# A change to a kernel

A Trainium2 kernel in raw Bass. Each change is traced through the code before it is run; then its result is given, and at the end why.

## The inputs

From the reference program:

~~~python
D_MODEL = 1024
BATCH = 1
SEQ = 256
DEPTH = 2
N_A_LAYERS = DEPTH // 2
N_B_LAYERS = DEPTH - N_A_LAYERS
FOX_HEADS = 16
FOX_HEAD_DIM = D_MODEL // FOX_HEADS
FOX_WIDTH = FOX_HEADS * FOX_HEAD_DIM
FOX_IN_COLS = 3 * FOX_WIDTH + FOX_HEADS
MLA_HEADS = 8
QK_NOPE_DIM = 128
QK_ROPE_DIM = 64
V_HEAD_DIM = 128
Q_LORA_RANK = 384
KV_LORA_RANK = 256
ROPE_BASE = 10000.0
D_FF = 4 * D_MODEL
Q_BLOCK = 128
EPS = 1e-6
N_MIXERS = 2
GLA_HEADS = 4
GLA_KEY_DIM = D_MODEL // 2
GLA_VAL_DIM = D_MODEL
GLA_HEAD_K = GLA_KEY_DIM // GLA_HEADS
GLA_HEAD_V = GLA_VAL_DIM // GLA_HEADS
GLA_GATE_RANK = 16
GLA_GATE_TAU = 16.0
GLA_CHUNK = 64
GLA_IN_DIM = 2 * GLA_KEY_DIM + 2 * GLA_VAL_DIM + GLA_GATE_RANK
SC_WIDTH = D_MODEL
CONV_WIDTH = 3
D_FF_2 = ((8 * D_MODEL // 3 + 255) // 256) * 256
N_GLA = (DEPTH + 1) // 2
N_SC = DEPTH // 2
RMS_EPS = 1e-6
_drawn_inputs = setup_inputs
def setup_inputs(seed=0):
    out = dict(first_inputs(seed))
    for name, value in second_inputs(seed + 1).items():
        if name != "x":
            out[name + "_2"] = value
    return out
def setup_inputs(seed=0):
    import zlib
    import numpy as np
    out = dict(_drawn_inputs(seed))
    spreads = {}
    factors = {'kv_norm_g': 7.687,
     'mla_kv_a_norm_g': 7.947,
     'mla_q_a_norm_g': 8.0,
     'norm_ffn_g_2': 4.701,
     'gla_head_norm_g_2': 8.0,
     'final_norm_g_2': 2.861}
    for name, (base, spread) in spreads.items():
        noise = np.random.default_rng([zlib.crc32(name.encode()), seed]).standard_normal(out[name].shape)
        drawn = base * np.exp(spread * noise) if base else spread * noise
        out[name] = __import__('jax').numpy.asarray(drawn.astype(out[name].dtype))
    for name, factor in factors.items():
        out[name] = (out[name] * factor).astype(out[name].dtype)
    return out
~~~

## The kernel

This version passes the check below. Parts that the changes do not touch are left out, as marked.

~~~python
from contextlib import ExitStack
import numpy as np
import concourse.bass as bass
from concourse import mybir
F32 = mybir.dt.float32
F32R = mybir.dt.float32r
U32 = mybir.dt.uint32
ALU = mybir.AluOpType
ACT = mybir.ActivationFunctionType
ds = bass.ds
P = 128
T = 256
TT = T // P
D = 1024
KD = D // P
EPS = 1e-6
FOX_H, FOX_DH = 16, 64
MLA_H, NOPE, ROPE, VDIM = 8, 128, 64, 128
QLORA, KVLORA = 384, 256
DFF = 4 * D
DFF2 = 2816
NT2 = DFF2 // P
GLA_H, GLA_DK, GLA_DV, GLA_C = 4, 128, 256, 64
# ... lines 24 to 27 left out
MASKED = -1.0e30
CW = 256
CHUNK = KD * CW
W_HALF = CHUNK // 2 + 64
RAW_SLOTS = 4
W_SLOTS = 2
AHEAD = 3
FOX_LAG = 8
FOX_T = 14
# ... lines 37 to 43 stand in the diff
C0 = {}
N_CHUNKS = 0
for _name, _n in STAGES:
    C0[_name] = N_CHUNKS
    N_CHUNKS += _n
VEC = {}
N_VEC = 0
for _name, _n in [("mix0", 8), ("ffn0", 8), ("kv", 8), ("mix1", 8), ("ffn1", 8), ("final1", 8), ("mix2", 8),
                  ("ffn2", 8), ("mix3", 8), ("ffn3", 8), ("final2", 8), ("kv_a", 2), ("q_a", 3), ("head", 8),
                  ("sc_conv", 24), ("conv0", 132), ("conv1", 132)]:
    VEC[_name] = N_VEC
    N_VEC += _n
VEC["x1"] = N_VEC
VEC["final1_sq"] = N_VEC + KD
CON = {}
# ... lines 59 to 65 stand in the diff
    con = np.zeros((P, N_CON), np.float32)
    at = lambda name, n: con[:, CON[name]:CON[name] + n]
    i = np.arange(P)
    at("ones", 128)[:] = 1.0
    at("ident", 128)[:] = np.eye(P)
    at("mask", 256)[:, 128:] = np.where(i[None, :] <= i[:, None], 0.0, MASKED)
    tri = np.where(np.arange(T)[:, None] <= np.arange(T)[None, :], -1.0 / FOX_SCALE, 0.0)
    at("tri", 512)[:] = tri.reshape(TT, P, T).transpose(1, 0, 2).reshape(P, 512)
    same = (i[:, None] // GLA_C) == (i[None, :] // GLA_C)
    upto = i[:, None] <= i[None, :]
    at("tri_chunk", 128)[:] = np.where(same & upto, 1.0 / GATE_TAU, 0.0)
    at("tile_mask", 128)[:] = np.where(upto, 1.0, 0.0)
    inv = (1.0 / (np.float32(10000.0) ** (np.arange(0, ROPE, 2, dtype=np.float32) / np.float32(ROPE)))).astype(np.float32)
    ang = np.arange(T, dtype=np.float32)[:, None] * inv[None, :]
    at("cos", 256)[:] = np.tile(np.cos(ang).T, (4, 1))
    at("sin", 256)[:] = np.tile(np.sin(ang).T, (4, 1)) * np.where(i % ROPE < ROPE // 2, -1.0, 1.0)[:, None]
# ... lines 82 to 87 stand in the diff
    with ctx:
        used = [16512]
        def sb(name, shape, dt=F32, at=None):
            n = int(np.prod(shape[1:])) * 4
            if at is None:
                at = used[0]
                used[0] += (n + 31) // 32 * 32
            return nc.alloc_sbuf_tensor_at(name, shape, dt, offset=at)
        def split_tiles(name, n, past):
# ... lines 97 to 111 left out
        con = sb("con", [P, N_CON])
# ... lines 113 to 115 left out
        sqt_x1 = sb("sqt_x1", [P, T])
        var = sb("var", [P, T + TT])
        var_x1 = sb("var_x1", [P, T + TT])
        std = sb("std", [P, T + TT])
# ... lines 120 to 134 left out
        f_v = sb("f_v", [P, TT, D])
# ... lines 136 to 152 left out
        m_v = sb("m_v", [P, TT, D])
# ... lines 154 to 172 left out
        g_v = sb("g_v", [P, TT, D])
# ... lines 174 to 193 left out
        misc = bank("misc")
        gla_bank = [trans, score[0], score[1], misc]
# ... lines 196 to 199 left out
        def far_keys():
            return g_kk[:, :, K_B:K_B + T].rearrange("p h (t s) -> p h t s", t=TT)[:, :, :, 0:GLA_C]
        ones = con[:, CON["ones"]:CON["ones"] + 128]
        ident = con[:, CON["ident"]:CON["ident"] + 128]
        mask = con[:, CON["mask"]:CON["mask"] + 256]
        tri = con[:, CON["tri"]:CON["tri"] + 512].rearrange("p (t n) -> p t n", t=TT)
        tri_chunk = con[:, CON["tri_chunk"]:CON["tri_chunk"] + 128]
        cos_t = con[:, CON["cos"]:CON["cos"] + 256]
# ... lines 208 to 213 stand in the diff
        x_landed = [sem(f"x_landed{i}") for i in range(4)]
        vec_landed = sem("vec_landed")
        ones_landed = sem("ones_landed")
        con_landed = sem("con_landed")
        fox_small_landed = sem("fox_small_landed")
        gla_small_landed = sem("gla_small_landed")
        first_landed = [sem("first_landed0"), sem("first_landed1")]
        first_hi_ready = sem("first_hi_ready")
# ... lines 222 to 242 left out
        stat_done = sem("stat_done")
        var_ready = sem("var_ready")
        std_ready = sem("std_ready")
        turned = sem("turned")
        out_scaled = [sem(f"out_scaled{t}") for t in range(TT)]
        rstd_ready = sem("rstd_ready")
# ... lines 249 to 281 left out
        out_gained = sem("out_gained")
        sc_ready = sem("sc_ready")
        dve_own = sem("dve_own")
        out_landed = sem("out_landed")
# ... lines 286 to 288 left out
        DE, AE = {}, {}
# ... lines 290 to 323 left out
        def trans_place(g):
            return misc if g in TWO_BANKS and g % 2 else trans
# ... lines 326 to 331 left out
            return (tmp, tmp2)[k // 4][:, k % 4, :]
        CV = {"CU0": 0, "SI": 44, "CU1": 52}
        CONV = {"CU0": 0, "CU1": 44}
        SL = {"GG": 0, "CU0": 8, "CU1": 30}
        NORMS = {}
        n_t = 0
        for n, (name, tiles, tok, feats) in enumerate(
                [("mix0", 0, True, D), ("ffn0", 8, False, D), ("mix1", 8, True, D), ("kv_a", 2, True, KVLORA),
                 ("q_a", 3, True, QLORA), ("ffn1", 8, False, D), ("final1", 8, True, D), ("mix2", 0, True, D),
                 ("ffn2", 8, False, D), ("mix3", 8, False, D), ("ffn3", 8, False, D), ("final2", 7, True, D)]):
            NORMS[name] = (n, tiles, n_t, tok, feats)
            n_t += tiles
        ROOTS = ["mix0", "mix1", "kv_a", "q_a", "mix2", "final1", "ffn2", "mix3", "ffn3", "final2"]
        def sums_before(name):
            n, _, tiles_before, _, _ = NORMS[name]
            return tiles_before + n - 1 - (n > NORMS["mix2"][0])
        def out_bank(t, e):
            return (score[t], (trans, gemm[(TURN["CD1"] + 2) % 4])[t])[e]
        def out_half(t, e):
            at = 4 * t + 2 * e
            return x[:, at:at + 2, :].rearrange("p k t -> p (k t)")
        def stat_cols(name):
            if name in ("final2", "q_a"):
                return slice(T, T + TT)
            return slice(0, T + TT if NORMS[name][3] else T)
        def rstd_of(name):
            return rstd[:, NORMS[name][0] % 3, :]
# ... lines 359 to 373 left out
        def first_half(h):
            at = h % 2 * (CHUNK // 2)
            return w_raw[:, C0["FQA"] + h // 2, at:at + CHUNK // 2].rearrange("p (k n) -> p k n", k=KD)
# ... lines 377 to 387 left out
        def split_half(t, c, j):
            kind, nk = kind_of(c)
            w = 1 if kind == "narrow" and j else HALF[kind]
            at = j * W_HALF + shift_of(c)
            return t[:, c % W_SLOTS, at:at + nk * w].rearrange("p (k n) -> p k n", k=nk)
# ... lines 393 to 397 left out
        def _(sp):
            def load(c, dst, src, it=STRAIGHT):
                if c >= RAW_SLOTS:
                    sp.wait_ge(w_lo_ready, halves_before(c - RAW_SLOTS + 1, 0, it))
                sp.dma_start(dst, src).then_inc(raw_landed[c % RAW_SLOTS], 16)
# ... lines 403 to 406 left out
            def plain(stage, w, cols):
                for j, col in enumerate(cols):
                    c = C0[stage] + j
                    load(c, full(c), ktiles(w)[:, :, col:col + CW])
            def up(stage, w):
                with sp.Fori(0, 4) as i:
# ... lines 413 to 415 left out
            def down(stage, w):
                with sp.Fori(0, 4) as i:
# ... lines 418 to 420 left out
            def conv_up(stage, w):
                def body(i, cc, it):
                    c = C0[stage] + cc
                    col = (cc // 2) * CW + (cc % 2) * DFF2 + i * (2 * CW)
                    src = ktiles(w)[:, :, ds(col, CW)] if it[1] else ktiles(w)[:, :, col:col + CW]
# ... lines 426 to 428 left out
                with sp.Fori(0, 5) as i:
                    for cc in range(2, 6):
                        body(i, cc, (i, 4, 8))
            def conv_down(stage, w):
                def body(i, cc, it):
                    c = C0[stage] + cc
                    k0, nk = sum(CD_K[:cc % 4]), CD_K[cc % 4]
                    cols = ds(i * CW, CW) if it[1] else slice((cc // 4) * CW, (cc // 4 + 1) * CW)
                    load(c, full(c)[:, 0:nk, :], ktiles(w)[:, k0:k0 + nk, cols], it)
                with sp.Fori(0, 3) as i:
# ... lines 439 to 442 left out
            w = io["fox_w_in"][0]
            def first(h):
                return io["w_first"][:, h * (CHUNK // 2):(h + 1) * (CHUNK // 2)].rearrange("p (k n) -> p k n", k=KD)
            load(C0["FG"], chunk_view(w_raw, 0, "narrow"), io["w_gate"].rearrange("p (k n) -> p k n", k=KD))
            for i in range(4):
                ks = slice(2 * i, 2 * i + 2)
                sp.dma_start(x[:, ks, :], io["xP"].rearrange("p (k t) -> p k t", t=T)[:, ks, :]).then_inc(x_landed[i], 16)
            for i in range(2):
                ks = slice(4 * i, 4 * i + 4)
                sp.dma_start(first_half(0)[:, ks, :], first(0)[:, ks, :]).then_inc(first_landed[i], 16)
            load(C0["FQA"], first_half(1), first(1))
            sp.dma_start(first_half(2), first(2)).then_inc(second_landed, 16)
            load(C0["FQA"] + 1, first_half(3), first(3))
            sp.dma_start(ones, io["con"][:, 0:P]).then_inc(ones_landed, 16)
            sp.dma_start(f_bias[:], io["fox_b_f"][0].rearrange("(h o) -> h o", o=1)).then_inc(fox_small_landed, 16)
            load(C0["FQB"], full(C0["FQB"]), ktiles(w)[:, :, CW:2 * CW])
            sp.dma_start(con[:, P:N_CON], io["con"][:, P:N_CON]).then_inc(con_landed, 16)
            for j in range(3, 8):
                c = C0["FQB"] + j - 2
                col = CW * (j // 2) + D * (j % 2)
                load(c, full(c), ktiles(w)[:, :, col:col + CW])
            sp.dma_start(g_bias[:], io["gla_b_gate_2"][0:1, :].partition_broadcast(P)).then_inc(gla_small_landed, 16)
            sp.dma_start(g_up[:], io["g_up"]).then_inc(gla_small_landed, 16)
            plain("FV", w, [2 * D + CW * j for j in range(4)])
            plain("FO", io["fox_w_out"][0], [CW * j for j in range(4)])
            up("U0", io["ffn_w_up"][0])
            down("D0", io["ffn_w_down"][0])
            c = C0["KVQ"]
            wkv, wq = ktiles(io["mla_w_kv_a"]), ktiles(io["mla_w_q_a"][0])
            load(c, full(c), wkv[:, :, 0:KVLORA])
            load(c + 1, full(c + 1), wq[:, :, 0:256])
            sp.wait_ge(w_lo_ready, halves_before(c + 2 - RAW_SLOTS + 1, 0))
            for dst, src in [(full(c + 2)[:, :, 0:64], wkv[:, :, KVLORA:KVLORA + ROPE]),
                             (full(c + 2)[:, :, 64:128], wkv[:, :, KVLORA:KVLORA + ROPE]),
                             (full(c + 2)[:, :, 128:256], wq[:, :, 256:384])]:
                sp.dma_start(dst, src).then_inc(raw_landed[(c + 2) % RAW_SLOTS], 16)
            wkvb = io["mla_w_kv_b"].rearrange("(k p) (h n) -> p k h n", p=P, h=MLA_H)
            wqb = io["mla_w_q_b"][0].rearrange("(k p) (h n) -> p k h n", p=P, h=MLA_H)
            for stage, w, heads, cols in (("KB", wkvb, slice(0, 8), slice(0, NOPE)), ("QR", wqb, slice(0, 8), slice(NOPE, NOPE + ROPE)),
                                          ("QA", wqb, slice(0, 4), slice(0, NOPE)), ("VB", wkvb, slice(0, 8), slice(NOPE, NOPE + VDIM)),
                                          ("QN", wqb, slice(4, 8), slice(0, NOPE))):
                c = C0[stage]
                kind, nk = kind_of(c)
                sp.wait_ge(w_lo_ready, halves_before(c - RAW_SLOTS + 1, 0))
                for k in range(nk):
                    dst = chunk_view(w_raw, c % RAW_SLOTS, kind)[:, k, :].rearrange("p (h n) -> p h n", h=heads.stop - heads.start)
                    sp.dma_start(dst, w[:, k, heads, cols]).then_inc(raw_landed[c % RAW_SLOTS], 16)
            plain("MO", io["mla_w_out"][0], [CW * j for j in range(4)])
            up("U1", io["ffn_w_up"][1])
            down("D1", io["ffn_w_down"][1])
            w = io["gla_w_in_2"][0]
            c = C0["GA"]
            load(c, full(c)[:, :, 0:GATE_ROWS], ktiles(io["g_low"]))
            plain("GQK", w, [CW * j for j in range(4)])
            plain("GV", w, [D + CW * j for j in range(4)])
            plain("GG", w, [2 * D + CW * j for j in range(4)])
            plain("GO", io["gla_w_out_2"][0], [CW * j for j in range(4)])
            conv_up("CU0", io["ffn_w_up_2"][0])
            conv_down("CD0", io["ffn_w_down_2"][0])
            plain("SI", io["sc_w_in_2"][0], [CW * (j // 3) + D * ((j % 3 + 1) % 3) for j in range(12)])
# ... lines 503 to 511 stand in the diff
            zeroed = [0]
            def zero(name):
                n, tiles, before, _, _ = NORMS[name]
                pool.wait_ge(stat_done, n)
                nc.gpsimd.memset(ssq[:], 0.0).then_inc(pool_sum, 1)
            def add(name, m, tile, i=0, step=0):
                n, tiles, before, _, _ = NORMS[name]
                t = before + m + step * i - KD * ((n > NORMS["mix1"][0]) + (n > NORMS["final1"][0])) - 5 * (n > NORMS["q_a"][0])
# ... lines 520 to 522 left out
                nc.gpsimd.tensor_tensor(ssq[:], ssq[:], sqt[:], ALU.add).then_inc(pool_sum, 1)
            def latent(name, m, tile):
                pool.wait_ge(lat_squared, tile + 1)
                pool.wait_ge(pool_sum, sums_before(name) + 1 + m)
                nc.gpsimd.tensor_tensor(ssq[:], ssq[:], tmp_of(tile), ALU.add).then_inc(pool_sum, 1)
            def straight(name, sig, base):
                zero(name)
                for m in range(NORMS[name][1]):
                    pool.wait_ge(sig, base + m + 1)
                    add(name, m, x[:, m, :])
            def gate(stage):
# ... lines 534 to 539 left out
                def low(t, i):
                    y = tmp[:, 2 + t % 2, :]
                    hi, lo = (hid[:, t, k, :] if isinstance(i, int) else hid[:, ds(4 * i + t, 1), k, :] for k in range(2))
                    pool.wait_ge(act_hi_ready, AT[stage] + t + 1 + 4 * i)
                    nc.gpsimd.tensor_tensor(lo, y, hi.bitcast(F32), ALU.subtract).then_inc(act_ready, 1)
# ... lines 545 to 553 left out
            zero("mix1")
            sums = sums_before("mix1")
            with pool.Fori(0, 4) as i:
                for j in range(2):
                    pool.wait_ge(x_squared, 1 + j + 2 * i)
                    pool.wait_ge(pool_sum, sums + 1 + j + 2 * i)
                    nc.gpsimd.tensor_tensor(ssq[:], ssq[:], tmp2[:, 2 * j, :], ALU.add).then_inc(pool_sum, 1)
            zero("kv_a")
            for m in range(2):
                latent("kv_a", m, m)
            zero("q_a")
            for m in range(3):
                latent("q_a", m, 2 + m)
# ... lines 567 to 578 left out
            zero("final1")
            nc.gpsimd.memset(ssq_x1[:], 0.0).then_inc(x1_sum, 1)
            sums = sums_before("final1")
            with pool.Fori(0, 4) as i:
                for j in range(2):
                    pool.wait_ge(x1_squared, 4 * i + 2 * j + 2)
                    pool.wait_ge(x1_sum, 1 + j + 2 * i)
                    nc.gpsimd.tensor_tensor(ssq_x1[:], ssq_x1[:], tmp2[:, 2 * j + 1, :], ALU.add).then_inc(x1_sum, 1)
                    pool.wait_ge(pool_sum, sums + 1 + j + 2 * i)
                    nc.gpsimd.tensor_tensor(ssq[:], ssq[:], tmp2[:, 2 * j, :], ALU.add).then_inc(pool_sum, 1)
            pool.wait_ge(dve_evac, DE["GQK"] + 1)
            nc.gpsimd.memset(g_sT[:], 0.0).then_inc(gla_zeroed, 1)
            for h in range(GLA_H):
                pool.wait_ge(gla_act, 15 + 4 * h)
                nc.gpsimd.tensor_tensor(tmp_of(2 * h), tmp_of(2 * h), tmp_of(2 * h + 1), ALU.add).then_inc(head_sq, 1)
# ... lines 594 to 596 left out
            straight("ffn2", dve_evac, DE["GO"])
            gate("CU0")
            straight("mix3", dve_evac, DE["CD0"])
            straight("ffn3", dve_evac, DE["SO"])
            gate("CU1")
            straight("final2", dve_evac, DE["CD1"])
        @block.tensor
        def _(pe):
            freed = [None] * 4
            def take_bank(stage, n, done):
# ... lines 607 to 609 left out
                freed[b] = done
# ... lines 611 to 613 left out
            def feature_block(ps, c, j, act, k0=0, col=0, start=True, stop=True, tiles=None, rows=P, ahead_of=None):
                wh, wl = split_half(w_hi, c, j), split_half(w_lo, c, j)
                nk, cols = kind_of(c)[1], slice(col, col + rows)
                last = None
                for k in range(nk):
# ... lines 619 to 622 left out
                    nc.tensor.matmul(ps, wh[:, k, cols], act[:, k0 + k, 0, :], start=start and k == 0, stop=False)
                    nc.tensor.matmul(ps, wh[:, k, cols], act[:, k0 + k, 1, :], start=False, stop=False)
                    last = nc.tensor.matmul(ps, wl[:, k, cols], act[:, k0 + k, 0, :], start=False,
# ... lines 626 to 644 left out
            def token_block(ps, wh, wl, t, act):
                tok = slice(t * P, (t + 1) * P)
# ... lines 647 to 652 left out
            def stat(name):
                n, tiles, _, tok, _ = NORMS[name]
                if name == "mix2":
                    pe.wait_ge(x1_sum, 1 + KD)
                    pe.wait_ge(probsT_ready, FOX_H + MLA_H)
                    to, sums = trans, ssq_x1
                elif name == "mix0":
                    pe.wait_ge(first_sum, 1)
                    to, sums = misc, ssq
                else:
                    pe.wait_ge(pool_sum, sums_before(name) + 1 + tiles)
                    pe.wait_ge(var_ready, n)
                    to, sums = misc, ssq
                if name == "final2":
                    for t in range(TT):
                        cols, col = slice(t * P, (t + 1) * P), slice(T + t, T + t + 1)
                        nc.tensor.matmul(to[:, col], sums[:, cols], ones[:, 0:1], start=t == 0, stop=False)
                    pe.wait_ge(last_sq, 1)
                    for t in range(TT):
                        cols, col = slice(t * P, (t + 1) * P), slice(T + t, T + t + 1)
                        last = nc.tensor.matmul(to[:, col], sqt_x1[:, cols], ones[:, 0:1], start=False, stop=t == TT - 1)
                    last.then_inc(stat_done, 1)
                    return
                if name != "q_a":
                    last = nc.tensor.matmul(to[:, 0:T], ones, sums[:], start=True, stop=True)
                if tok:
                    for t in range(TT):
                        last = nc.tensor.matmul(to[:, T + t:T + t + 1], sums[:, t * P:(t + 1) * P], ones[:, 0:1],
                                                start=True, stop=True)
                last.then_inc(stat_done, 1)
            def plain(stage, act, tiles, evac, base, nch=4, first=0, early=0):
                if early:
# ... lines 685 to 691 left out
            def token_half(stage, n, act, evac, base):
                c, t = C0[stage] + n // 2, n % 2
                split_ready(c, 1)
                def both_halves(w):
                    at = shift_of(c)
                    v = w[:, c % W_SLOTS, :].rearrange("p (j m) -> p j m", j=2)[:, :, at:at + CHUNK // 2]
# ... lines 698 to 703 left out
            def first_out(stage, ctx, n, tiles):
                ps = misc if n == 0 else gemm[(TURN[stage] + n) % 4]
# ... lines 706 to 717 left out
            def up(stage, tiles, norm):
# ... lines 719 to 732 left out
                stat(norm)
# ... lines 734 to 751 left out
            def conv_up(stage, tiles, norm):
# ... lines 753 to 763 left out
                for n in range(4):
                    body(n, STRAIGHT, 0)
                    if n == 0:
                        stat(norm)
# ... lines 768 to 794 left out
            def transposes(n, prob, base, slots):
                g = base + n
                to = trans_place(g)
# ... lines 798 to 800 left out
                nc.tensor.transpose(to[:, 0:128], prob[:, n % slots, 0:128], ident)
                nc.tensor.transpose(to[:, 128:256], prob[:, n % slots, 128:256], ident)
                nc.tensor.transpose(to[:, 256:384], prob[:, n % slots, 256:384], ident).then_inc(transposed, 1)
# ... lines 804 to 808 left out
            def first_sums():
                pe.wait_ge(ones_landed, 16)
                stat("mix0")
# ... lines 812 to 821 left out
            def fox_scores(h):
# ... lines 823 to 829 left out
                for q, cols, keys in ((0, slice(0, 128), 128), (1, slice(128, 384), 256)):
                    for e in range(2):
                        r = slice(64 * e, 64 * e + 64)
                        nc.tensor.matmul(score[e][:, cols], f_q[r, h // 2, q * P:(q + 1) * P], f_k[r, h // 2, 0:keys],
                                         start=True, stop=False)
                    for e in range(2):
                        r = slice(64 * e, 64 * e + 64)
                        last = nc.tensor.matmul(score[e][:, cols], f_sel[r, h + e, :], f_cum[r, 0:keys], start=False, stop=True)
                        if q:
                            last.then_inc(scores_done, 1)
            def fox_value(h, t, last_block):
                r = slice(64 * (h % 2), 64 * (h % 2) + 64)
                cols = slice(64 * h, 64 * h + 64)
# ... lines 843 to 958 left out
            def mla_pv(h):
                cols = slice(VDIM * h, VDIM * h + VDIM)
# ... lines 961 to 1019 left out
            def gla_scores(t):
                pe.wait_ge(gla_dve, 11)
                for h in range(GLA_H):
                    for c in range(2):
                        at = c * GLA_C
# ... lines 1025 to 1081 left out
            for n in range(24):
                c, j = C0["SI"] + n // 2, n % 2
                split_ready(c, j)
                g, part = n // 6, (n % 6) // 2
                done = (act_evac, AE["SI"] + 2 * g + j + 1) if part == 0 else (dve_evac, DE["SI"] + 4 * g + 2 * (part - 1) + j + 1)
# ... lines 1087 to 1093 left out
            def turn(k):
# ... lines 1095 to 1097 left out
                last.then_inc(turned, 1)
# ... lines 1099 to 1104 left out
        def _(act):
            act.dma_start(vec[:, 0:N_VEC], io["vec"]).then_inc(vec_landed, 16)
# ... lines 1107 to 1125 left out
            def round_tile(dst, src, scale=None):
                if scale is None:
                    nc.scalar.copy(dst, src).then_inc(act_hi_ready, 1)
                else:
                    nc.scalar.activation(dst, src, ACT.Copy, scale=scale).then_inc(act_hi_ready, 1)
            def root(name):
                act.wait_ge(var_ready, NORMS[name][0] + 1)
                cols = stat_cols(name)
                nc.scalar.activation(std[:, cols], (var_x1 if name == "mix2" else var)[:, cols], ACT.Sqrt).then_inc(std_ready, 1)
# ... lines 1135 to 1159 left out
            def down(stage, names, sums, gained=False):
                nc.scalar.preload_act_table(ACT.Sqrt)
                with act.Fori(0, 4) as i:
# ... lines 1163 to 1165 left out
                    act.wait_ge(pool_sum, sums_before(sums) + 1 + 2 * i)
                    for j in range(2):
# ... lines 1168 to 1173 left out
                        if gained:
                            g = vec[:, ds(2 * i + VEC[sums] + j, 1)]
                            nc.scalar.activation(tmp2[:, 2 * j + 1, :], x[:, t, :], ACT.Square, scale=g).then_inc(x1_squared, 1)
            def conv_up(stage, down, conv, norm):
                def step(n, it, i):
# ... lines 1179 to 1188 left out
                    col = VEC[conv] + 3 * tile + 2
# ... lines 1190 to 1193 left out
                    nc.scalar.activation(tmp[:, n % 4, :], tmp2[:, 2 + n % 2, :], ACT.Copy, scale=w).then_inc(tap_ready, 1)
# ... lines 1195 to 1234 left out
            def exps(n, base, logit, prob, nmax, total, scale, slots):
# ... lines 1236 to 1239 left out
                for q, cols in ((0, slice(0, 128)), (1, slice(128, 384))):
                    nc.scalar.activation(prob[:, n % slots, cols], logit[:, n % 2, cols], ACT.Exp, bias=nmax[:, n % 2, q:q + 1],
                                         scale=q_scale[:, 0, q:q + 1] if scale is None else scale, accum_out=total[:, n % slots, q:q + 1]).then_inc(probs_ready, 1)
# ... lines 1243 to 1255 left out
                round_tile(act_a[:, k, 0, :], x[:, k, :], gain("mix0", k))
# ... lines 1257 to 1271 left out
            for s in range(27):
# ... lines 1273 to 1278 left out
                if s == 4:
# ... lines 1280 to 1282 left out
                    nc.scalar.activation(f_exp[:], f_exp[:], ACT.Ln, bias=1.0).then_inc(gate_step, 1)
# ... lines 1284 to 1288 left out
                if 17 <= s < 24 and s % 2:
                    g = (s - 17) // 2
                    act.wait_ge(half_done, 2 * (C0["FV"] + g) + 2)
                    for t in range(TT):
                        nc.scalar.activation(f_v[:, t, g * CW:(g + 1) * CW], bank_of("FV", 2 * g + t)[:, 0:CW], ACT.Copy,
                                             scale=rstd_of("mix0")[:, T + t:T + t + 1]).then_inc(act_evac, 1)
# ... lines 1295 to 1303 left out
            for n in range(6):
                prep(C0["KVQ"] + n // 2, n % 2)
                if n == 4:
                    root("kv_a")
                else:
# ... lines 1309 to 1312 left out
                    round_tile(m_act[:, m, 0, :], ps, gain("kv_a", m) if m < 2 else gain("q_a", m - 2))
                if n == 0:
                    root("mix1")
                    act.wait_ge(var_ready, NORMS["mix1"][0] + 1)
                    nc.scalar.activation(eps_in[:], var[:, 0:T + TT], ACT.Copy, scale=EPS).then_inc(eps_ready, 1)
            def rotate(n):
                act.wait_ge(dve_evac, DE["KVQ"] + 1 if n == 0 else DE["QR"] + n)
                src = m_kr_raw[:] if n == 0 else m_qr_raw[:, n - 1, :]
                for to, frm in ((0, 32), (32, 0), (64, 96), (96, 64)):
                    nc.scalar.copy(tmp_of(n)[to:to + 32, :], src[frm:frm + 32, :]).then_inc(half_turned[n], 1)
            rotate(0)
            prep(C0["KB"], 0)
            root("q_a")
# ... lines 1326 to 1330 left out
            for s in range(MLA_H + 5):
# ... lines 1332 to 1336 left out
                if s in (2, 3):
                    j = s - 2
                    act.wait_ge(half_done, 2 * C0["VB"] + j + 1)
                    act.wait_ge(rstd_ready, ROOTS.index("kv_a") + 1)
                    for t in range(TT):
                        nc.scalar.activation(m_v[:, t, 512 * j:512 * j + 512], bank_of("VB", 2 * j + t)[:], ACT.Copy,
                                             scale=rstd_of("kv_a")[:, T + t:T + t + 1]).then_inc(act_evac, 1)
# ... lines 1344 to 1354 left out
            down("D1", [("x1", act_a)], "final1", gained=True)
# ... lines 1356 to 1361 left out
            for n in range(8):
                prep(C0["GQK"] + n // 2, n % 2)
                if n == 0:
                    root("mix2")
                if n == 4:
# ... lines 1367 to 1369 left out
                    step(nc.scalar.activation(g_e[:], g_e[:], ACT.Ln, bias=1.0))
            prep(C0["GV"], 0)
            for g in range(2):
                act.wait_ge(gla_pe, 3 + g)
                hs = slice(2 * g, 2 * g + 2)
# ... lines 1375 to 1377 left out
                for c in range(2):
                    step(nc.scalar.activation(key_tiles(c)[:, hs], v[:, :, :, c, :], ACT.Exp, scale=-1.0))
            for n in range(8):
                c = C0["GV"] + n // 2
                if n == 0:
                    act.wait_ge(rstd_ready, ROOTS.index("mix2") + 1)
                if n % 2:
                    act.wait_ge(half_done, 2 * c + 2)
                    for t in range(TT):
                        nc.scalar.activation(g_v[:, t, (n // 2) * CW:(n // 2 + 1) * CW], bank_of("GV", n - 1 + t)[:, 0:CW], ACT.Copy,
                                             scale=rstd_of("mix2")[:, T + t:T + t + 1]).then_inc(act_evac, 1)
# ... lines 1389 to 1394 left out
                if n == 2:
                    act.wait_ge(rstd_ready, ROOTS.index("final1"))
                    root("final1")
# ... lines 1398 to 1407 left out
            for n in range(8):
                if n < 7:
                    prep(C0["GG"] + n // 2, n % 2)
                if n in (1, 2):
                    for m in range(4 * (n - 1), 4 * (n - 1) + 4):
# ... lines 1413 to 1415 left out
                        step(nc.scalar.activation(g_o[:, m, :], gla_bank[m % 4][:, 0:T], ACT.Copy, scale=gain("head", m)))
                        step(nc.scalar.activation(tmp_of(m), gla_bank[m % 4][:, 0:T], ACT.Square))
                if n == 3:
                    act.wait_ge(gla_dve, 14)
                    step(nc.scalar.activation(g_std, g_var, ACT.Sqrt))
# ... lines 1421 to 1439 left out
            residual("GO", "ffn2")
            conv_up("CU0", "CD0", "conv0", "ffn2")
            conv_down("CD0", "mix3")
            for n in range(24):
# ... lines 1444 to 1446 left out
                if n == 0:
                    root("mix3")
                g, part = n // 6, (n % 6) // 2
                m = 2 * g + j
                if part == 0:
# ... lines 1452 to 1455 left out
                if part == 1:
                    act.wait_ge(sc_ready, m + 1)
                    nc.scalar.activation(tmp[:, j, :], tmp2[:, j, :], ACT.Copy,
                                         scale=gain("sc_conv", 3 * m + 2)).then_inc(tap_ready, 1)
                if part == 2:
                    act.wait_ge(dve_evac, DE["SI"] + 4 * g + 2 + j + 1)
                    round_tile(act_b[:, m, 0, :], tmp[:, 2 + j, :])
            residual("SO", "ffn3")
            conv_up("CU1", "CD1", "conv1", "ffn3")
            conv_down("CD1", None)
            for k in range(KD):
                act.wait_ge(dve_evac, DE["CD1"] + k + 1)
# ... lines 1468 to 1478 stand in the diff
            def prep(c, j, it=STRAIGHT, first=False):
                nxt = (c, j) if first else ahead(c, j)
                if nxt is None:
                    return
                nc_, nj = nxt
                dve.wait_ge(w_hi_ready, halves_before(nc_, nj, it) + 1)
                nc.vector.tensor_tensor(split_half(w_lo, nc_, nj), raw_half(nc_, nj), split_half(w_hi, nc_, nj).bitcast(F32),
                                        ALU.subtract).then_inc(w_lo_ready, 1)
            def low_tile(n, dst, src, hi, scale=None, extra=None):
                dve.wait_ge(act_hi_ready, n + 1)
                if scale is None:
                    nc.vector.tensor_tensor(dst, src, hi.bitcast(F32), ALU.subtract).then_inc(act_ready, 1)
                else:
                    nc.vector.scalar_tensor_tensor(out=dst, in0=src, scalar=scale, in1=hi.bitcast(F32), op0=ALU.mult,
                                                   op1=ALU.subtract).then_inc(act_ready, 1)
            def variance(name):
                n, _, _, tok, feats = NORMS[name]
                cols = stat_cols(name)
                dve.wait_ge(stat_done, n + 1)
                if n and name in ROOTS:
                    dve.wait_ge(std_ready, ROOTS.index("mix2" if name == "final1" else name))
                if name in ("kv_a", "q_a"):
                    dve.wait_ge(eps_ready, 1)
                    nc.vector.scalar_tensor_tensor(out=var[:, cols], in0=misc[:, cols], scalar=1.0 / feats, in1=eps_in[:, cols],
                                                   op0=ALU.mult, op1=ALU.add).then_inc(var_ready, 1)
                    return
                nc.vector.tensor_scalar(var[:, cols], misc[:, cols], 1.0 / feats, EPS, ALU.mult,
                                        ALU.add).then_inc(var_ready, 1)
            def inverse_rms(name):
                n = ROOTS.index(name)
                cols = stat_cols(name)
                dve.wait_ge(std_ready, n + 1)
                nc.vector.reciprocal(rstd_of(name)[:, cols], std[:, cols]).then_inc(rstd_ready, 1)
                dve.wait_ge(rstd_ready, n + 1)
            def norm(name):
                variance(name)
                inverse_rms(name)
            def inverse_square(name):
                variance(name)
                dve.wait_ge(var_ready, NORMS[name][0] + 1)
                link(nc.vector.reciprocal(rstd_of(name)[:, 0:T], var[:, 0:T]))
# ... lines 1520 to 1524 left out
            def residual(stage, name, at, first=None):
                for n in range(8):
# ... lines 1527 to 1529 left out
                    nc.vector.tensor_tensor(x[:, n, :], ps[:, 0:T], x[:, n, :], ALU.add).then_inc(dve_evac, 1)
                    if n < 7:
                        prep(c, j)
                    low_tile(AT[at] + n, act_a[:, n, 1, :], x[:, n, :], act_a[:, n, 0, :], gain(name, n))
# ... lines 1534 to 1548 left out
            def down(stage, norm_name, names, at):
                inverse_square(norm_name)
                with dve.Fori(0, 4) as i:
                    it = (i, 4, 2)
                    def low(j, m):
                        t = ds(2 * i + j, 1)
                        name, dst = names[m]
                        low_tile(AT[at] + len(names) * j + m + 2 * len(names) * i, dst[:, t, 1, :], x[:, t, :],
                                 dst[:, t, 0, :], vec[:, ds(2 * i + VEC[name] + j, 1)])
                    for cc in range(4):
                        for j in range(2):
                            c = C0[stage] + cc
                            prep(c, j, it)
                            if cc == 3:
# ... lines 1563 to 1565 left out
                                nc.vector.tensor_tensor(tmp[:, j, :], bank_of(stage, j)[:, 0:T], rstd_of(norm_name)[:, 0:T],
# ... lines 1567 to 1571 left out
                                nc.vector.tensor_tensor(x[:, t, :], x[:, t, :], tmp[:, j, :], ALU.add).then_inc(resid_ready, 1)
                    for m in range(len(names)):
                        low(1, m)
            def conv_up(stage, conv, norm_name):
                def step(n, it, i):
                    c, j = C0[stage] + n // 2, n % 2
                    if n == 0:
                        prep(c, j, it)
                        norm(norm_name)
# ... lines 1581 to 1583 left out
                    nc.vector.tensor_tensor(tmp2[:, 2 + n % 2, :], bank_of(stage, n)[:, 0:T], rstd_of(norm_name)[:, 0:T],
# ... lines 1585 to 1588 left out
                def taps(n, i):
                    tile = 2 * (n // 4) + n % 2 + (NT2 if n % 4 >= 2 else 0)
                    col = VEC[conv] + 3 * tile
                    w0, w1 = (vec[:, col + k:col + k + 1] if isinstance(i, int) else vec[:, ds(col + k + 12 * i, 1)] for k in range(2))
                    y, u = tmp[:, n % 4, :], tmp2[:, 2 + n % 2, :]
                    dve.wait_ge(tap_ready, CV[stage] + n + 1 + 8 * i)
                    nc.vector.scalar_tensor_tensor(out=y[:, 1:T], in0=u[:, 0:T - 1], scalar=w1, in1=y[:, 1:T],
                                                   op0=ALU.mult, op1=ALU.add).then_inc(tap_mid, 1)
                    dve.wait_ge(tap_mid, CV[stage] + n + 1 + 8 * i)
                    nc.vector.scalar_tensor_tensor(out=y[:, 2:T], in0=u[:, 0:T - 2], scalar=w0, in1=y[:, 2:T],
                                                   op0=ALU.mult, op1=ALU.add).then_inc(conv_done, 1)
# ... lines 1600 to 1605 left out
            def conv_down(stage, name, at):
                def low(j, it, i):
                    if it[1]:
                        t = ds(2 * i + j, 1)
                        low_tile(AT[at] + j + 2 * i, act_a[:, t, 1, :], x[:, t, :], act_a[:, t, 0, :],
                                 vec[:, ds(2 * i + VEC[name] + j, 1)])
                    else:
                        low_tile(AT[at] + 6 + j, act_a[:, 6 + j, 1, :], x[:, 6 + j, :], act_a[:, 6 + j, 0, :],
                                 gain(name, 6 + j))
                def body(cc, it, i):
                    c = C0[stage] + cc
                    last = cc % 4 == 3
                    for j in range(2):
# ... lines 1619 to 1621 left out
                        if last:
# ... lines 1623 to 1627 left out
                            nc.vector.tensor_tensor(xt, ps, xt, ALU.add).then_inc(dve_evac, 1)
# ... lines 1629 to 1636 left out
            def scaled(stage, n, half, dst, norm_name, rows=P):
                dve.wait_ge(half_done, half)
                nc.vector.tensor_tensor(dst, bank_of(stage, n)[0:rows, 0:T], rstd_of(norm_name)[0:rows, 0:T],
# ... lines 1640 to 1643 left out
            def maxima(n, base, logit, rmax, nmax, scale):
# ... lines 1645 to 1654 left out
                else:
                    nc.vector.tensor_scalar(nmax[:, n % 2, :], rmax[:, n % 2, :], -scale, None, ALU.mult).then_inc(negmax_ready, 1)
# ... lines 1657 to 1686 left out
            for s in range(27):
                if s == 0:
                    dve.wait_ge(sq_x, 4)
                    nc.vector.tensor_tensor(tmp[:, 0:2, :], tmp[:, 0:2, :], tmp[:, 2:4, :], ALU.add).then_inc(dve_own, 1)
# ... lines 1691 to 1695 left out
                    nc.vector.tensor_tensor(ssq[:], tmp[:, 0, :], tmp[:, 1, :], ALU.add).then_inc(first_sum, 1)
# ... lines 1697 to 1703 left out
                if s == 4:
                    dve.wait_ge(act_evac, AE["FG"] + 1)
                    dve.wait_ge(fox_small_landed, 16)
                    link(nc.vector.tensor_tensor(f_z[:], f_z[:], rstd_of("mix0")[0:FOX_H, 0:T], ALU.mult))
                    nc.vector.tensor_scalar(f_z[:], f_z[:], f_bias[:], None, ALU.add).then_inc(gate_step, 2)
# ... lines 1709 to 1778 left out
            for i, scale in enumerate((MLA_SCALE, -MLA_SCALE)):
                nc.vector.tensor_scalar(q_scale[:, i, :], rstd_of("q_a")[:, T:T + TT], scale, None, ALU.mult).then_inc(q_scaled, 1)
            dve.wait_ge(q_scaled, 2)
            prep(C0["KB"], 1)
            def rope(n):
# ... lines 1784 to 1786 left out
                nc.vector.tensor_tensor(dst, tmp_of(n), m_lat[:, n, :], ALU.add).then_inc(rope_step, 1)
# ... lines 1788 to 1819 left out
            variance("final1")
            dve.wait_ge(var_ready, NORMS["final1"][0] + 1)
            link(nc.vector.tensor_scalar(var_x1[:], var[:], EPS, None, ALU.mult))
            dve.wait_ge(stat_done, NORMS["mix2"][0] + 1)
            nc.vector.scalar_tensor_tensor(out=var_x1[:], in0=trans[:, 0:T + TT], scalar=1.0 / D, in1=var_x1[:], op0=ALU.mult,
                                           op1=ALU.add).then_inc(var_ready, 1)
            inverse_rms("mix2")
            scaled("GA", 0, 2 * C0["GA"] + 2, g_aT[:], "mix2", rows=GATE_ROWS)
# ... lines 1828 to 1835 left out
            for n in range(8):
# ... lines 1837 to 1839 left out
                scaled("GQK", n, 2 * c + j + 1, (g_q, g_k)[n // 4][:, n % 4, :], "mix2")
                if n == 3:
                    for t in range(TT):
                        dve.wait_ge(gla_pe, 1 + t)
                        dve.wait_ge(gla_small_landed, 32)
                        link(nc.vector.tensor_tensor(g_z[:, t, :], score[t][:], g_bias[:], ALU.add))
# ... lines 1846 to 1857 left out
            for n in range(8):
                prep(C0["GV"] + n // 2, n % 2)
                if n == 0:
                    for g in range(2):
                        dve.wait_ge(gla_act, 5 + 3 * g)
                        hs = slice(2 * g, 2 * g + 2)
# ... lines 1864 to 1867 left out
                        link(nc.vector.tensor_tensor(g_end[:, hs, 0:1], ends[:, :, 0:1], ends[:, :, 1:2], ALU.add))
# ... lines 1869 to 1887 left out
                if n == 4:
                    inverse_rms("final1")
                if n == 6:
                    near_scores(0)
                if n >= 5:
                    for k in ((0, 1, 2), (3, 4, 5), (6, 7))[n - 5]:
                        nc.vector.scalar_tensor_tensor(out=x[:, k, :], in0=x[:, k, :], scalar=gain("final1", k),
                                                       in1=rstd_of("final1")[:, 0:T], op0=ALU.mult,
# ... lines 1896 to 1905 left out
            for n in range(8):
# ... lines 1907 to 1919 left out
                scaled("GG", n, 2 * c + j + 1, g_g[:, n, :], "mix2")
                if n == 2:
                    dve.wait_ge(gla_pe, 16)
                    step(nc.vector.tensor_scalar(g_var, misc[:, 0:T], 1.0 / GLA_DV, EPS, ALU.mult, ALU.add))
# ... lines 1924 to 1940 left out
            residual("GO", "ffn2", "GO")
            conv_up("CU0", "conv0", "ffn2")
            conv_down("CD0", "mix3", "CD0")
            for n in range(24):
# ... lines 1945 to 1947 left out
                if n == 0:
                    norm("mix3")
                    link(nc.vector.tensor_tensor(rstd_sq[:], rstd_of("mix3")[:, 0:T], rstd_of("mix3")[:, 0:T], ALU.mult))
                g, part = n // 6, (n % 6) // 2
                m = 2 * g + j
                ps = bank_of("SI", n)[:, 0:T]
                if part == 1:
# ... lines 1955 to 1962 left out
                    nc.vector.scalar_tensor_tensor(out=y[:, 1:T], in0=v[:, 0:T - 1], scalar=gain("sc_conv", 3 * m + 1),
                                                   in1=y[:, 1:T], op0=ALU.mult, op1=ALU.add).then_inc(tap_mid, 1)
                    dve.wait_ge(tap_mid, CV["SI"] + m + 1)
                    link(nc.vector.scalar_tensor_tensor(out=y[:, 2:T], in0=v[:, 0:T - 2], scalar=gain("sc_conv", 3 * m),
                                                        in1=y[:, 2:T], op0=ALU.mult, op1=ALU.add))
                    link(nc.vector.tensor_tensor(y, y, rstd_of("mix3")[:, 0:T], ALU.mult))
                if part == 2:
                    dve.wait_ge(half_done, 2 * c + j + 1)
                    if g:
                        dve.wait_ge(act_ready, AT["sc"] + m - 2 + 1)
                    nc.vector.tensor_tensor(tmp[:, 2 + j, :], ps, tmp[:, j, :], ALU.mult).then_inc(dve_evac, 1)
                    if n < 23:
                        prep(c, j)
                    low_tile(AT["sc"] + m, act_b[:, m, 1, :], tmp[:, 2 + j, :], act_b[:, m, 0, :])
                    if n == 23:
                        prep(c, j)
# ... lines 1979 to 1988 stand in the diff
            "sc_w_out_2", "ffn_w_up_2", "ffn_w_down_2"]
def kernel(**inputs):
    import concourse.bacc as bacc
    from concourse.bass_utils import run_bass_kernel_spmd
    a = {name: np.ascontiguousarray(v) for name, v in inputs.items()}
    tiles = lambda v: v.reshape(-1, P).T
    taps = lambda v: v.reshape(-1, P, 3).transpose(1, 0, 2).reshape(P, -1)
    vec = np.concatenate(
# ... lines 1997 to 2004 left out
    first = [rows(w_in[:, col:col + P]) for col in (0, P, D, D + P)]
    gate_low = a["gla_w_in_2"][0][:, 3 * D:3 * D + GATE_RANK]
    gate_up = np.zeros((GATE_ROWS, 512), np.float32)
    gate_up[0:GATE_RANK] = gate_up[32:GATE_ROWS] = a["gla_w_gate_up_2"][0]
    arrays.update(g_low=np.concatenate([gate_low, gate_low, gate_low], axis=1), g_up=gate_up)
    arrays.update(w_gate=rows(w_in[:, 3 * D:3 * D + FOX_H]))
    arrays.update(xP=rows(a["x"][0].T), w_first=np.ascontiguousarray(np.concatenate(first, axis=1)), vec=np.ascontiguousarray(vec), con=shape_constants())
    nc = bacc.Bacc("TRN2", target_bir_lowering=False, num_devices=1)
    io = {name: nc.dram_tensor(f"in_{name}", v.shape, mybir.dt.from_np(v.dtype), kind="ExternalInput").ap()
          for name, v in arrays.items()}
    io["out"] = nc.dram_tensor("outP", (T, D), F32, kind="ExternalOutput").ap()
    build(nc, io)
    r = run_bass_kernel_spmd(nc, [{f"in_{name}": v for name, v in arrays.items()}], core_ids=[0])
    return r.results[0]["outP"].reshape(1, T, D)
~~~

## The check

Each version is built for the chip and then run in the instruction-level simulator with its race detector on. The run must end, and the outputs must be finite and agree with the reference within bounds. A version can fail by a data race, a semaphore race, a deadlock, NaN or inf, wrong values, a read of memory that it has not written, or a refusal by the build. The simulator fills memory that was never written with NaN and refuses most reads of bytes that still belong to an earlier tile.

## Change 1, to the kernel above

~~~diff
--- before.py
+++ after.py
@@ -37,7 +37,8 @@
 CD_K = (6, 6, 5, 5)
 K_A, K_X, K_B = 0, 128, 256
 GATE_ROWS = 32 + GATE_RANK
-OUT_RUNS = ((0, 0), (1, 0), (0, 1), (1, 1))
+OUT_PARTS = (((0, slice(0, 256)), (0, slice(256, 512)), (1, slice(0, 512))), ((0, slice(0, 512)), (1, slice(0, 512))))
+OUT_RUNS = ((0, 1, 0, 256), (1, 1, 0, 512), (0, 3, 256, 1024), (1, 2, 512, 1024))
 STAGES = [("FG", 1), ("FQA", 2), ("FQB", 6), ("FV", 4), ("FO", 4), ("U0", 16), ("D0", 16), ("KVQ", 3), ("KB", 1), ("QR", 1),
           ("QA", 1), ("VB", 1), ("QN", 1), ("MO", 4), ("U1", 16), ("D1", 16), ("GA", 1), ("GQK", 4), ("GV", 4), ("GG", 4), ("GO", 4),
           ("CU0", 22), ("CD0", 16), ("SI", 12), ("SO", 4), ("CU1", 22), ("CD1", 16)]
@@ -59,7 +60,7 @@
 N_CON = 0
 for _name, _n in [("ones", 128), ("ident", 128), ("mask", 256), ("tri", 512), ("tri_chunk", 128), ("cos", 256),
                   ("sin", 256), ("tile_mask", 128), ("pick", FOX_H),
-                  ("head_row", 3 * 32 + P)]:
+                  ("head_row", 3 * 32 + P), ("eps", 1)]:
     CON[_name] = N_CON
     N_CON += _n
 def shape_constants():
@@ -82,6 +83,7 @@
     for h in range(FOX_H):
         at("pick", FOX_H)[[64 * (h % 2) + h, 64 * (h % 2) + 32 + h], h] = 1.0
     at("head_row", 3 * 32 + P)[:, 3 * 32] = 1.0
+    at("eps", 1)[:] = EPS
     return con
 def build(nc, io):
     ctx = ExitStack()
@@ -208,6 +210,7 @@
         sin_t = con[:, CON["sin"]:CON["sin"] + 256]
         pick = con[:, CON["pick"]:CON["pick"] + FOX_H]
         head_row = con[:, CON["head_row"]:CON["head_row"] + 3 * 32 + P]
+        eps = con[:, CON["eps"]:CON["eps"] + 1]
         tile_mask = con[:, CON["tile_mask"]:CON["tile_mask"] + 128].bitcast(U32)
         def gain(name, k):
             return vec[:, VEC[name] + k:VEC[name] + k + 1]
@@ -503,9 +506,10 @@
             plain("SO", io["sc_w_out_2"][0], [CW * j for j in range(4)])
             conv_up("CU1", io["ffn_w_up_2"][1])
             conv_down("CD1", io["ffn_w_down_2"][1])
-            for t, e in OUT_RUNS:
-                sp.wait_ge(out_scaled[t], e + 1)
-                sp.dma_start(io["out"][t * P:(t + 1) * P, e * 512:(e + 1) * 512], out_half(t, e)).then_inc(out_landed, 16)
+            for t, parts, lo, hi in OUT_RUNS:
+                sp.wait_ge(out_scaled[t], parts)
+                done = x[:, 4 * t:4 * t + 4, :].rearrange("p k t -> p (k t)")
+                sp.dma_start(io["out"][t * P:(t + 1) * P, lo:hi], done[:, lo:hi]).then_inc(out_landed, 16)
             sp.wait_ge(out_landed, 16 * len(OUT_RUNS))
         @block.gpsimd
         def _(pool):
@@ -1468,11 +1472,13 @@
                 if k == KD - 1:
                     nc.scalar.activation(sqt_x1[:], x[:, k, :], ACT.Square).then_inc(last_sq, 1)
                 nc.scalar.activation(tmp_of(k), x[:, k, :], ACT.Copy, scale=gain("final2", k)).then_inc(out_gained, 1)
-            root("final2")
+            n, cols = NORMS["final2"][0], stat_cols("final2")
+            act.wait_ge(stat_done, n + 1)
+            nc.scalar.activation(std[:, cols], misc[:, cols], ACT.Sqrt, bias=eps, scale=1.0 / D).then_inc(std_ready, 1)
             act.wait_ge(rstd_ready, len(ROOTS))
-            for e in range(2):
+            for e, part in OUT_PARTS[1]:
                 act.wait_ge(turned, 4 * e + 4)
-                nc.scalar.activation(out_half(1, e), out_bank(1, e)[:], ACT.Copy,
+                nc.scalar.activation(out_half(1, e)[:, part], out_bank(1, e)[:, part], ACT.Copy,
                                      scale=rstd_of("final2")[:, T + 1:T + 2]).then_inc(out_scaled[1], 1)
         @block.vector
         def _(dve):
@@ -1979,10 +1985,10 @@
             residual("SO", "ffn3", "SO")
             conv_up("CU1", "conv1", "ffn3")
             conv_down("CD1", None, None)
-            norm("final2")
-            for e in range(2):
+            inverse_rms("final2")
+            for e, part in OUT_PARTS[0]:
                 dve.wait_ge(turned, 4 * e + 4)
-                nc.vector.tensor_scalar(out_half(0, e), out_bank(0, e)[:], rstd_of("final2")[:, T:T + 1], None,
+                nc.vector.tensor_scalar(out_half(0, e)[:, part], out_bank(0, e)[:, part], rstd_of("final2")[:, T:T + 1], None,
                                         ALU.mult).then_inc(out_scaled[0], 1)
 _WEIGHTS = ["fox_w_in", "fox_b_f", "fox_w_out", "mla_w_kv_a", "mla_w_kv_b", "mla_w_q_a", "mla_w_q_b", "mla_w_out",
             "ffn_w_up", "ffn_w_down", "gla_w_in_2", "gla_b_gate_2", "gla_w_out_2", "sc_w_in_2",
~~~

### Trace

1. The diff, hunk by hunk.
- Constants: `OUT_RUNS` becomes four (t, parts, lo, hi) tuples, and `OUT_PARTS` lists (e, slice) pairs per token tile.
- `CON`: one column "eps" is added at the end, so `N_CON` grows by 1; this touches SBUF `con` and the DRAM array "con".
- `shape_constants`: that column is filled with `EPS`.
- `eps`: a [P, 1] view of `con`.
- sync: four output DMAs with new bounds, waiting on `out_scaled`.
- scalar: `root("final2")` is replaced by a wait on `stat_done` and a Sqrt from PSUM `misc` into `std`; the scaling loop is sliced by `OUT_PARTS[1]`.
- vector: `norm("final2")` becomes `inverse_rms("final2")`, which removes `variance("final2")`; its scaling loop goes by `OUT_PARTS[0]`.

2. Constants column. The old widths sum to 128+128+256+512+128+256+256+128+16+224 = 2032, so "eps" is column 2032 and `N_CON` is 2033. `shape_constants` allocates `np.zeros((P, N_CON))`, and the "eps" write fills [128, 1]. The DRAM tensor takes its shape from that array. `sp.dma_start(con[:, P:N_CON], io["con"][:, P:N_CON])` carries columns 128 to 2032, so "eps" lands in the same transfer as `ident`. In SBUF, 8128 bytes becomes 8132, padded to 8160: 32 bytes of growth per partition. The total cannot be formed because most allocations are left out, and the growth is small.

3. Is `eps` ordered after its DMA for ScalarE? The DMA increments `con_landed`. The printed lines do not show who waits on that semaphore. `ident` lies in the same transfer, and PE reads it in `transposes` in the first layer, long before the final statistic. A wait on `con_landed` that covers `ident` on PE precedes `last.then_inc(stat_done, 1)` of final2, and ScalarE waits `act.wait_ge(stat_done, n + 1)` before using `eps`. The wait itself is on a left-out line, but the transfer is a single one counted as a whole 16, so a covered `ident` means a covered `eps`.

4. The new activation. `n` is 11: the order is mix0 0, ffn0 1, mix1 2, kv_a 3, q_a 4, ffn1 5, final1 6, mix2 7, ffn2 8, mix3 9, ffn3 10, final2 11. The wait is `stat_done` >= 12. `stat` increments once per norm on PE, and in the final2 branch the increment sits on the last matmul. All increments come from one engine whose matmuls complete in program order, as the Trainium skill's page on TensorE states. So 12 means that the final2 sums are complete.
`stat_cols("final2")` is `slice(T, T + TT)`, columns 256 and 257. PE writes exactly `to[:, T + t:T + t + 1]` of `misc`, both t, in both passes. The read covers only written columns.
The value is sqrt(misc/1024 + 1e-6). The old path was misc × 1/feats + EPS with feats D = 1024, then Sqrt. They are the same formula.
Legality: ScalarE may read PSUM in fp32, and scale and bias may be an immediate and a [128, 1] pointer, as the skill's ScalarE page says. Input and output are both [128, 2].

5. Does anyone else touch bank `misc` at that time? After the final2 statistic the PE work is `turn`, whose targets are read through `out_bank`: `score[0]`, `trans`, `score[1]` and one of `gemm`. None is `misc`. VectorE no longer reads `misc` for final2. The previous VectorE reader, `variance("ffn3")`, precedes PE's write through `pe.wait_ge(var_ready, n)` with n = 11. Is 11 still reached? The removed increment is the twelfth; norms 0 to 10 still give eleven. So that wait is met and the collision question closes there.

6. Waits that go with the removed `variance("final2")`. It produced `var_ready` = 12. The printed waits for 12: `root("final2")` only, which is removed too. `stat` asks for at most 11. `variance` also waited `stat_done` 12 and `std_ready` 9 on VectorE. Nothing writes `var` for final2 now. `inverse_rms("final2")` waits `std_ready` >= 10, as `ROOTS.index("final2")` is 9. ScalarE's nine remaining roots plus the new activation give 10. Then `rstd_ready` reaches 10 = `len(ROOTS)`, which ScalarE waits for. There is no cycle: `last_sq` is incremented by ScalarE before its new wait, and PE needs that for the statistic. Lines 1099 to 1104 of PE are left out and cannot be judged.

7. May ScalarE overwrite `std` while VectorE still reads it? The latest reciprocal, for ffn3, reads columns 0 to 255, disjoint from 256 and 257. Those two were last read for final1, in `inverse_rms("final1")`, after which VectorE waits `rstd_ready`. Later VectorE increments of `dve_evac` for CD1 gate `straight("final2", dve_evac, DE["CD1"])` on GpSimd and ScalarE's `act.wait_ge(dve_evac, DE["CD1"] + k + 1)`. Thus the old read is complete and ordered.

8. Vector loop by hand. `OUT_PARTS[0]`: trip 1, e = 0, wait `turned` 4, columns 0:256 of `out_bank(0, 0)` = `score[0]`, into x[:, 0]; `out_scaled[0]` = 1. Trip 2, e = 0, columns 256:512, into x[:, 1]; 2. Trip 3, e = 1, wait `turned` 8, all 512 of `trans` into x[:, 2:4]; 3. The operands of each trip agree in shape, and only VectorE reads those banks.
Scalar loop: e = 0 from `score[1]` into x[:, 4:6], `out_scaled[1]` = 1; e = 1 from a `gemm` bank into x[:, 6:8], 2. Slice 0:512 is the whole half.

9. Are other readers of `x` finished when it is overwritten? ScalarE's gains and its Square of tile 7 stand before the new Sqrt on its FIFO. GpSimd's tile sums gate `stat` by `pool_sum`, and tile 7 by `last_sq`. VectorE writes only after `std_ready` 10, which ScalarE gives after `stat_done` 12. The chain still closes with `variance` gone.

10. Sync DMAs. Run 1: t = 0, needs 1, columns 0:256: trip 1 wrote them. Run 2: t = 1, needs 1, columns 0:512: written by scalar trip 1. Run 3: t = 0, needs 3, 256:1024: trips 2 and 3. Run 4: t = 1, needs 2, 512:1024. `done` is x[:, 4t:4t+4] flattened to 1024 columns, matching `out_half`'s offset 512e. Together all 256 × 1024 outputs are covered once. Each `out_scaled[t]` is fed by one engine. A DMA reading 0:256 overlaps trip 2 in time but not in bytes. `out_landed` is awaited at 64, the full sum of four transfers.

11. Names. `n`, `cols`, `part` in the scalar body are plain locals used at its end; `root` and `exps` bind their own `cols`. `done`, `lo`, `hi` are last in the sync body. No printed closure reads a rebound one afterwards.

12. Weighing. No printed line fails. The riskiest new access is ScalarE's direct read of `misc` with `eps`; `act.wait_ge(stat_done, n + 1)` closes it. What remains open are the unseen PE tail and the unseen space total, both minor. The forecast is a pass.

Verdict before the run: it passes the check (chance of passing: 90 in 100).

### Result

The version passed the check. It also gave the right result on a Trainium2 chip.

## Why change 1 passed

A near version failed with a data race:

~~~text
PsumBankConflict: PSUM bank conflict (core 0): DVE READ(score0) and the earlier PE WRITE(score0) both use PSUM bank 4, partitions 0-31, and nothing orders them: the earlier instruction is PE instruction #9437 and engine DVE is only synchronized with PE instructions through #9434.
Prior Instruction I-7497 :  PE Matmult wait:S[out_gained]>=4 out=[dt.float32@score0_set+384:[[512, 128], [1, 128]]] in=[dt.float32@con_56_set+128:[[2033, 128], [1, 128]], dt.float32@tmp_65_set+768:[[1024, 128], [1, 128]]] start_tensor_calc=True stop_tensor_calc=True is_transpose=True tile_size=(128, 128) tile_position=(0, 0) 
[cut]
~~~

From that version to this one (the hunks that bear on the fault; 6 others are left out):

~~~diff
--- before.py
+++ after.py
@@ -1472,7 +1473,10 @@
                     nc.scalar.activation(sqt_x1[:], x[:, k, :], ACT.Square).then_inc(last_sq, 1)
                 nc.scalar.activation(tmp_of(k), x[:, k, :], ACT.Copy, scale=gain("final2", k)).then_inc(out_gained, 1)
-            act.wait_ge(rstd_ready, len(ROOTS) + 1)
+            n, cols = NORMS["final2"][0], stat_cols("final2")
+            act.wait_ge(stat_done, n + 1)
+            nc.scalar.activation(std[:, cols], misc[:, cols], ACT.Sqrt, bias=eps, scale=1.0 / D).then_inc(std_ready, 1)
+            act.wait_ge(rstd_ready, len(ROOTS))
             for e, part in OUT_PARTS[1]:
-                act.wait_ge(turned, 4 * e + part.stop // P)
+                act.wait_ge(turned, 4 * e + 4)
                 nc.scalar.activation(out_half(1, e)[:, part], out_bank(1, e)[:, part], ACT.Copy,
                                      scale=rstd_of("final2")[:, T + 1:T + 2]).then_inc(out_scaled[1], 1)
@@ -1982,10 +1986,7 @@
             conv_up("CU1", "conv1", "ffn3")
             conv_down("CD1", None, None)
-            n, cols = NORMS["final2"][0], stat_cols("final2")
-            dve.wait_ge(stat_done, n + 1)
-            nc.vector.tensor_scalar(rstd_of("final2")[:, cols], misc[:, cols], EPS, -0.5, ALU.add, ALU.mult).then_inc(rstd_ready, 1)
-            dve.wait_ge(rstd_ready, len(ROOTS) + 1)
+            inverse_rms("final2")
             for e, part in OUT_PARTS[0]:
-                dve.wait_ge(turned, 4 * e + part.stop // P)
+                dve.wait_ge(turned, 4 * e + 4)
                 nc.vector.tensor_scalar(out_half(0, e)[:, part], out_bank(0, e)[:, part], rstd_of("final2")[:, T:T + 1], None,
                                         ALU.mult).then_inc(out_scaled[0], 1)
~~~

The change slices `out_bank(0, e)` into column parts, so the easy break is to start on a part while PE is still filling the rest of that PSUM bank. The line that keeps it right is `dve.wait_ge(turned, 4 * e + 4)`, and on ScalarE `act.wait_ge(turned, 4 * e + 4)`: part 0:256 waits for all four `turn` steps of its bank, not for its own two.

The near version waited `4 * e + part.stop // P`. For the first vector part that is 256 // 128 = 2. The message shows a DVE read of `score0` against a PE transpose to `score0_set+384`, whose wait is `out_gained>=4`, the fourth tile. DVE was ordered only through PE #9434, and the write is #9437. Columns 0:256 and 384:512 are disjoint, yet both lie in bank 4.

The rule comes from the message and the skill's PSUM page: two engines may not use one bank and 32-partition quadrant at once, whatever the columns.

The split still lets the first output DMA start before the rest of its half is scaled, because `out_scaled` is raised per part and that DMA waits for 1. The new Sqrt reads columns 256 and 257 of `misc` after `stat_done` 12, and `eps` comes by the same transfer as `ident`.

The trace in hindsight. The forecast was right. Recounted: 2032 old columns and 2033 new, and the near version's message also has a `con` stride of 2033; `stat_done` 12; `std_ready` 10; `out_landed` 64.

Step 8 recorded the deciding waits, `turned` 4 and 8. It closed the bank question only with "only VectorE reads those banks" and never asked whether PE still writes columns 256:512 during trip 1. Step 12 then named the `misc` read as riskiest, while the near version broke at the sliced bank.

Step 3 rested on left-out lines for the wait on `con_landed`, and step 2 left the space total unformed. The pass settles both for the build and the simulator.

To carry over. When the evacuation of a PSUM bank is cut into column parts, check that each part's wait still covers every PE write to the whole bank, because disjoint columns of one bank and quadrant still conflict.
